# A change to a kernel

A Trainium2 kernel in Tile for eight cores. Each change is traced through the code before it is run; then its result is given, and at the end why.

## The inputs

From the reference program:

~~~python
D_MODEL = 1024
BATCH = 1
SEQ = 128
DEPTH = 1
DEC_BATCH = 1
DEC_SEQ = 512
PAST_LEN = 128
GRID_W = 64
EPS = 1e-6
FOURIER_GROUPS = 8
FOURIER_GROUP_DIM = 128
FOURIER_DIM = FOURIER_GROUPS * FOURIER_GROUP_DIM
D_INNER = 2 * D_MODEL
HEAD_DIM = 64
N_HEADS = D_INNER // HEAD_DIM
N_GROUPS = 4
HEADS_PER_GROUP = N_HEADS // N_GROUPS
D_STATE = 128
GN = N_GROUPS * D_STATE
CONV_DIM = D_INNER + 2 * GN
CONV_W = 5
CHUNK = 128
COL_Z = FOURIER_DIM
COL_XBC = COL_Z + D_INNER
COL_DT = COL_XBC + CONV_DIM
COL_GATE = COL_DT + 2 * N_HEADS
D_IN_PROJ = COL_GATE + 2 * D_MODEL
PEER_HEADS = 8
N_KEYS = 128
N_EXPERTS = N_KEYS * N_KEYS
D_KEY = 256
HALF_KEY = D_KEY // 2
TOPK = 16
TOKEN_BLOCK = 128
kernel_name = 'hybrid_fnet_ssd_peer_diffusion_step'
~~~

The reference program's inputs, by name, type and shape, before any split over the cores:

~~~text
x_prompt: bfloat16 [1, 128, 1024]
x_sample: bfloat16 [1, 512, 1024]
state_ssd: bfloat16 [1, 1, 2, 32, 64, 128]
c: bfloat16 [1, 1024]
c_ctx: bfloat16 [1024]
w_ada: bfloat16 [1, 1024, 6144]
b_ada: bfloat16 [1, 6144]
norm_mix_pre: bfloat16 [1, 1024]
norm_mix_post: bfloat16 [1, 1024]
norm_ffn_pre: bfloat16 [1, 1024]
norm_ffn_post: bfloat16 [1, 1024]
w_in: bfloat16 [1, 1024, 8256]
w_conv: bfloat16 [1, 5, 3072]
b_conv: bfloat16 [1, 3072]
a_log: bfloat16 [1, 2, 32]
dt_bias: bfloat16 [1, 2, 32]
d_skip: bfloat16 [1, 2, 32]
ssd_norm: bfloat16 [1, 2048]
w_fourier: bfloat16 [1, 1024, 1024]
w_ssd_out: bfloat16 [1, 2048, 1024]
w_out: bfloat16 [1, 1024, 1024]
peer_query: bfloat16 [1, 1024, 2048]
peer_sub_keys: bfloat16 [1, 8, 2, 128, 128]
peer_u: bfloat16 [1, 16384, 1024]
peer_v: bfloat16 [1, 16384, 1024]
~~~

## The kernel

This version passes the check below. Parts that the changes do not touch are left out, as marked.

~~~python
import numpy as np
import concourse.bass as bass
from concourse import mybir
from concourse.kernels.custom_comms.mesh import tile_mesh_allgather_device, tile_mesh_alltoall_device
F32 = mybir.dt.float32
FR = mybir.dt.float32r
BF = mybir.dt.bfloat16
F16 = mybir.dt.float16
U32 = mybir.dt.uint32
ACT = mybir.ActivationFunctionType
OP = mybir.AluOpType
AX = mybir.AxisListType
GROUPS = [list(range(8))]
ALL = ("core_a", "core_b", "hbm")
COL_Z, COL_XBC, COL_DT, COL_GATE = 1024, 3072, 6144, 6208
EPS = 1e-6
def input_shard_spec():
    return {
        "x_prompt": (None, ALL, None),
        "x_sample": (None, ALL, None),
        "state_ssd": (None, None, None, ALL, None, None),
        "w_ada": (None, None, ALL),
# ... lines 23 to 32 left out
def _tables():
    i = np.arange(128)
    T = {}
# ... lines 36 to 46 left out
    T["mask"] = np.stack([np.tile(mf, (1, 4)), np.tile(mb, (1, 4))], axis=1).astype(np.float16)
# ... lines 48 to 50 left out
    k = np.arange(512)
    ang = 2 * np.pi * (np.outer(k, k) % 512) / 512
    cs = np.stack([np.cos(ang), -np.sin(ang)], axis=0) / np.sqrt(512)
    T["c512"] = np.ascontiguousarray(cs.reshape(2, 4, 128, 512).transpose(2, 0, 1, 3)).astype(np.float16)
    omega = (1.0 / (np.float32(10000.0) ** (np.arange(256, dtype=np.float32) / np.float32(256)))).astype(np.float32)
    r = np.arange(8, dtype=np.float32)
    c = np.arange(64, dtype=np.float32)
    ar = (r[:, None] * omega).astype(np.float32).astype(np.float64)
    ac = (c[:, None] * omega).astype(np.float32).astype(np.float64)
    rows = np.concatenate([np.sin(ar), np.cos(ar)], axis=1).astype(np.float32)
    cols = np.concatenate([np.sin(ac), np.cos(ac)], axis=1).astype(np.float32)
    n = np.arange(512)
    T["perow"] = np.ascontiguousarray(rows[n // 64])
    T["pecol"] = np.ascontiguousarray(cols)
    T["iota"] = np.tile(np.arange(128, dtype=np.float32)[None], (128, 1))
    sel = np.zeros((128, 5, 80), dtype=np.float32)
    for rr in range(8):
        for p in range(16):
            for t in range(5):
                sel[rr * 16 + p, t, t * 16 + p] = 1.0
    T["sel"] = sel
    cond = np.zeros((128, 80), dtype=np.float32)
    cond[:, 16:] = 1.0
    T["condm"] = cond
    return T
def kernel(tc, ins, outs):
    nc = tc.nc
    V, S, G, PE = nc.vector, nc.scalar, nc.gpsimd, nc.tensor
    dma = nc.sync.dma_start
    T = {k: nc.inline_tensor(v, name="tab_" + k) for k, v in _tables().items()}
# ... lines 81 to 83 left out
    with tc.sbuf_pool(name="persist", bufs=1) as PP:
        ident = PP.tile([128, 128], F32, name="ident")
        identb = PP.tile([128, 128], BF, name="identb")
        identh = PP.tile([128, 128], F16, name="identh")
        eps = PP.tile([128, 1], F32, name="eps")
        onesr = PP.tile([128, 128], FR, name="onesr")
        onesf = PP.tile([128, 128], F32, name="onesf")
        selb = PP.tile([128, 5, 80], BF, name="selb")
        vecT = PP.tile([128, 64], F32, name="vecT")
        mall = PP.tile([128, 8, 12], F32, name="mall")
        wq = PP.tile([128, 8, 256], BF, name="wq")
        hst = PP.tile([128, 4, 128], BF, name="hst")
        keysT = PP.tile([128, 2, 128], BF, name="keysT")
        mhalf = PP.tile([128, 1], F32, name="mhalf")
        V.memset(mhalf[:], -0.5)
        def rsqrt(out, val, eps_, p, n, eng, lo=0):
            eng.tensor_scalar(out, val, eps_, None, op0=OP.add)
            e = mhalf[lo:lo + p] if n == 1 else mhalf[lo:lo + p].to_broadcast([p, n])
            G.tensor_tensor(out, out, e, op=OP.pow)
        W3 = tc.sbuf_pool(name="w3", bufs=1)
        W3p = W3.__enter__()
        xoT = W3p.tile([128, 8, 80], F32, name="xoT")
        wssd = W3p.tile([128, 16, 1024], BF, name="wssd")
        rA32 = W3p.tile([128, 8, 240], F32, name="rA")
        rC32 = W3p.tile([128, 8, 200], F32, name="rC")
# ... lines 109 to 112 left out
        rG = rC32[:, :, 0:160].rearrange("p r (u c) -> p r u c", u=2)
        PJg = tc.sbuf_pool(name="pj", bufs=1, reuse_waits="tile")
        PJ = PJg.__enter__()
        with tc.sbuf_pool(name="ph1", bufs=1, side="right") as P1:
            hA = PJ.tile([128, 8, 8, 80], F16, name="hA")
            hB = PJ.tile([128, 8, 8, 80], BF, name="hB")
            wx = PJ.tile([128, 8, 256], BF, name="wx")
            wz = PJ.tile([128, 8, 256], BF, name="wz")
            wBC = PJ.tile([128, 8, 2, 128], BF, name="wBC")
            wdt = PJ.tile([128, 8, 2, 4], BF, name="wdt")
            wfi = PJ.tile([128, 8, 128], BF, name="wfi")
            wg = PJ.tile([128, 8, 2, 128], BF, name="wg")
            hvec = P1.tile([128, 3, 8], F32, name="hvec")
            sA32 = P1.tile([128, 8, 240], F32, name="sA")
            sC32 = P1.tile([128, 8, 200], F32, name="sC")
# ... lines 128 to 132 left out
            with tc.sbuf_pool(name="ph0", bufs=1, side="right") as P0, tc.psum_pool(name="ps0", bufs=2) as Q0:
                adma = nc.scalar.dma_start
                crow = P0.tile([16, 128], BF, name="crow")
# ... lines 136 to 138 left out
                wada = P0.tile([128, 8, 768], BF, name="wada")
# ... lines 140 to 142 left out
                xob = P0.tile([80, 1024], BF, name="xob")
                peo = P0.tile([80, 1024], F32, name="peo")
# ... lines 145 to 149 left out
                vrA = P0.tile([14, 128], BF, name="vrA")
# ... lines 151 to 158 left out
                csil = P0.tile([16, 128], F32, name="csil")
                S.activation(csil[:], crow[:], ACT.Silu)
                chl = P0.tile([16, 2, 128], BF, name="chl")
                V.tensor_copy(chl[:, 0, :], csil[:])
                V.tensor_sub(chl[:, 1, :], csil[:], chl[:, 0, :])
                cps = Q0.tile([128, 2, 16], BF, name="cps", tag="small")
                for i in range(2):
                    PE.transpose(cps[:, i, :], chl[:, i, :], identb[0:16, 0:16])
                scT = P0.tile([128, 4, 8], BF, name="scT")
                V.tensor_copy(scT[:].rearrange("p a k -> p (a k)"), cps[:].rearrange("p i c -> p (i c)"))
                vpa = Q0.tile([128, 14], BF, name="vpa", tag="small")
                PE.transpose(vpa[:], vrA[:], identb[0:14, 0:14])
                V.tensor_copy(vecT[:, 0:14], vpa[:])
                mps = Q0.tile([128, 6, 4], F32, name="mps", tag="small")
# ... lines 173 to 176 left out
                m0 = P0.tile([128, 6, 2], F32, name="m0")
                mmy = P0.tile([128, 6, 2], F32, name="mmy")
# ... lines 179 to 183 left out
                A1 = P0.tile([128, 8, 2], F32, name="A1")
# ... lines 185 to 189 left out
                ss = P0.tile([80, 1], F32, name="ss")
                rstd = P0.tile([80, 1], F32, name="rstd")
                xo = P0.tile([80, 1024], F32, name="xo")
                xn = P0.tile([80, 1024], F32, name="xn")
                junk = P0.tile([80, 1024], BF, name="junk")
# ... lines 195 to 199 left out
                h32 = P0.tile([128, 8, 80], F32, name="h32")
                hsH = P0.tile([128, 8, 80], F16, name="hsH")
                hsL = P0.tile([128, 8, 80], BF, name="hsL")
                tp = Q0.tile([128, 2, 4, 128], F32, name="tp", tag="tp")
# ... lines 204 to 220 left out
                vrB = P0.tile([50, 128], BF, name="vrB")
                hv16 = P0.tile([128, 3, 8], BF, name="hv16")
# ... lines 223 to 244 left out
                xq = Q0.tile([128, 2, 4, 128], F32, name="xq", tag="tp")
# ... lines 246 to 249 left out
                vps = Q0.tile([128, 50], BF, name="vps", tag="small")
# ... lines 251 to 253 left out
            with tc.sbuf_pool(name="ph1b", bufs=1, side="right") as P2, tc.psum_pool(name="ps1", bufs=1) as Q1:
                def mm(shape=(128, 512), dt=F32):
                    return Q1.tile(list(shape), dt, name="mm", tag="mm", bufs=3)
                def pj(shape=(128, 512), dt=F32):
                    return Q1.tile(list(shape), dt, name="pj", tag="pj", bufs=2)
                def mm2(shape=(128, 512), dt=F32):
                    return Q1.tile(list(shape), dt, name="mm2", tag="mm2", bufs=3)
                tri = P2.tile([128, 4, 128], F16, name="tri")
                mask = P2.tile([128, 2, 512], F16, name="mask")
                cdsd = P2.tile([128, 256], F16, name="cdsd")
                c128 = P2.tile([128, 2, 128], F16, name="c128")
                c512 = P2.tile([128, 2, 4, 512], F16, name="c512", tag="b8")
                trif = P2.tile([128, 4, 128], F32, name="trif")
                dma(out=tri[:], in_=T["tri"][:])
                dma(out=mask[:], in_=T["mask"][:])
                h0 = P2.tile([128, 2, 2, 128], BF, name="h0")
# ... lines 270 to 277 left out
                kn = P2.tile([128, 2, 128], BF, name="kn")
# ... lines 279 to 281 left out
                segs = ((0, 128), (128, 512))
                def hseg(src, k, a):
                    return src[:, :, k, 0:16] if a == 0 else src[:, :, k, 16:80]
                def projT(w, evac, lo=True):
                    for a, n in segs:
                        ps = pj()
                        o = ps[:, 0:n].rearrange("p (r q) -> p r q", r=8)
                        for k in range(8):
                            PE.matmul(o, lhsT=w(k), rhs=hseg(hA, k, a), start=(k == 0), stop=(k == 7 and not lo))
                        for k in range(8):
                            if lo:
                                PE.matmul(o, lhsT=w(k), rhs=hseg(hB, k, a), start=False, stop=(k == 7))
                        evac(ps[:, 0:n], a, n)
                def own(X, t):
                    return X[:, :, ..., 0:16] if t == 0 else X[:, 2 * t - 2:2 * t, ..., 16:80]
                def sq_(ap, t):
                    return ap.rearrange("p (s q) -> p s q", q=16 if t == 0 else 64)
                def pcol(a):
                    return 2 if a == 0 else 134
                xs = P2.tile([128, 2, 640], F32, name="xs")
                for u in range(2):
                    xpad = P2.tile([128, 648], F32, name="xpad", tag="xpad", bufs=2)
# ... lines 304 to 307 left out
                    acc = P2.tile([128, 644], F32, name="acc", tag="acc", bufs=2)
# ... lines 309 to 321 left out
                BC = P2.tile([128, 2, 640], F16, name="BC")
                for u in range(2):
                    bpad = P2.tile([128, 648], F16, name="bpad", tag="bpad", bufs=1)
# ... lines 325 to 328 left out
                    dg = P2.tile([128, 5, 128], F16, name="dg", tag="dg", bufs=1)
# ... lines 330 to 337 left out
                zs = P2.tile([128, 5, 256], F32, name="zs")
                dps = mm2([128, 5, 8])
                for t in range(5):
                    q = 16 if t == 0 else 64
                    hz = P2.tile([128, 2, 8, 128], F16, name="hz", tag="hz", bufs=2)
# ... lines 343 to 353 left out
                dt = P2.tile([128, 5, 8], F32, name="dt")
                dtm = P2.tile([128, 5, 8], F32, name="dtm")
# ... lines 356 to 361 left out
                aexp = P2.tile([128, 8], F32, name="aexp")
                S.activation(aexp[:], hvec[:, 0, :], ACT.Exp)
                dA = P2.tile([128, 2, 5, 4], F32, name="dA")
# ... lines 365 to 375 left out
                ex = P2.tile([128, 6, 5, 4], F32, name="ex")
                S.activation(ex[:].rearrange("p a t h -> p (a t h)"), dec[:].rearrange("p a b -> p (a b)"), ACT.Exp)
                dte = P2.tile([128, 2, 5, 4], F32, name="dte")
                for d in range(2):
                    V.tensor_tensor(dte[:, d], ex[:, 2 + d], dt[:, :, 4 * d:4 * d + 4], op=OP.mult)
                dsum = P2.tile([128, 4], F32, name="dsum")
                V.tensor_add(dsum[:], hvec[:, 2, 0:4], hvec[:, 2, 4:8])
                ldt = P2.tile([128, 5, 8], F32, name="ldt")
                V.tensor_scalar(ldt[:], dt[:], 1e-30, None, op0=OP.max)
                S.activation(ldt[:], ldt[:], ACT.Ln)
                dA16 = P2.tile([128, 2, 5, 4], F16, name="dA16")
# ... lines 387 to 390 left out
                lnb = P2.tile([128, 2, 5, 4], F32, name="lnb")
# ... lines 392 to 394 left out
                for d in range(2):
# ... lines 396 to 398 left out
                    h = P2.tile([128, 4, 64], F32, name="hcur", tag=f"hcur{d}")
# ... lines 400 to 405 left out
                ysq = P2.tile([128, 5], F32, name="ysq")
                def ssd1(t):
# ... lines 408 to 410 left out
                    cb = P2.tile([128, 128], F16, name="cb", tag="cb", bufs=2)
                    S.copy(cb[:], cbp[:])
                    D = []
                    for d in range(2):
# ... lines 415 to 419 left out
                        De = P2.tile([128, 4, 128], F16, name="De", tag="De", bufs=4)
# ... lines 421 to 423 left out
                    M = P2.tile([128, 4, 128], F16, name="M", tag="M", bufs=4)
# ... lines 425 to 427 left out
                def ssd2(t, M):
# ... lines 429 to 432 left out
                    y = P2.tile([128, 256], F32, name="y", tag="y", bufs=3)
                    V.tensor_tensor(y[:], yp[:], Dx[:, t].rearrange("p h q -> p (h q)"), op=OP.add)
                    if t > 0:
# ... lines 436 to 438 left out
                        off = P2.tile([128, 2, 4, 64], F32, name="off", tag="off", bufs=2)
# ... lines 440 to 445 left out
                    jk = P2.tile([128, 256], BF, name="jk", tag="jk", bufs=1)
                    S.activation(jk[:], y[:], ACT.Square, accum_out=ysq[:, t:t + 1])
                    return y
                def ssd3(t, y):
# ... lines 450 to 453 left out
                    for u in range(2):
# ... lines 455 to 457 left out
                        y32 = P2.tile([128, 128], F32, name="y32", tag="y32", bufs=3)
# ... lines 459 to 463 left out
                x16 = P2.tile([128, 5, 256], F16, name="x16")
                Dx = P2.tile([128, 5, 4, 64], F32, name="Dx")
                Bt = P2.tile([128, 5, 128], F16, name="Bt")
                he = P2.tile([128, 2, 5, 256], F16, name="he")
                xd = P2.tile([128, 2, 5, 4, 64], F16, name="xd")
# ... lines 469 to 508 left out
                pf = P2.tile([128, 640], F16, name="pf")
                projT(lambda k: wfi[:, k, :], lambda ps, a, n: V.tensor_copy(pf[:, a:a + n], ps), lo=False)
                Y = P2.tile([128, 5, 256], F16, name="Y", tag="xpad", bufs=2)
# ... lines 512 to 525 left out
                for u in range(2):
                    def evg(ps, a, n, u=u):
                        g32 = P2.tile([128, 512], F32, name="g32", tag="g32", bufs=1)
                        S.activation(g32[:, 0:n], ps, ACT.Tanh, scale=0.5)
                        V.tensor_scalar(sG[:, :, u, 0:16] if a == 0 else sG[:, :, u, 16:80],
                                        g32[:, 0:n].rearrange("p (s q) -> p s q", s=8),
                                        0.5, 0.5, op0=OP.mult, op1=OP.add)
                    projT(lambda k: wg[:, k, u, :], evg)
                PJg.__exit__(None, None, None)
                W4g = tc.sbuf_pool(name="w4", bufs=1, reuse_waits="tile")
                W4 = W4g.__enter__()
                wfo = W4.tile([128, 8, 1024], BF, name="wfo")
                wout = W4.tile([128, 8, 1024], BF, name="wout")
                tile_mesh_alltoall_device(tc, rC32[:], sC32[:], replica_groups=GROUPS)
                G.tensor_copy(wfo[:, 0:1, 0:8], rC32[:, :, 0])
                S.copy(wout[:, 0:1, 0:8], rC32[:, :, 0])
                dma(out=wfo[:], in_=ins["w_fourier"][0].rearrange("(k p) d -> p k d", p=128))
                dma(out=wout[:], in_=ins["w_out"][0].rearrange("(k p) d -> p k d", p=128))
        RXg = tc.sbuf_pool(name="rx", bufs=1, side="right", reuse_waits="tile")
        RX = RXg.__enter__()
        G2t = RX.tile([80, 1024], F32, name="G2t")
        x1T = RX.tile([128, 8, 80], F32, name="x1T")
        x1t = RX.tile([80, 1024], F32, name="x1t")
        RBg = tc.sbuf_pool(name="rb", bufs=1, side="right", reuse_waits="tile")
        RB = RBg.__enter__()
        UT = RB.tile([128, 8, 2048], BF, name="UT")
        h2A = RB.tile([128, 8, 8, 80], F16, name="h2A")
        h2L = RB.tile([128, 8, 8, 80], BF, name="h2L")
        with tc.sbuf_pool(name="ph2", bufs=1, side="right", reuse_waits="tile") as P3, tc.psum_pool(name="ps2", bufs=1) as Q2:
            hsend = P3.tile([128, 8, 80], F16, name="hsend")
            hsl = P3.tile([128, 8, 80], BF, name="hsl")
            S2n = P3.tile([128, 8, 80], F32, name="S2n")
            A2n = P3.tile([128, 8, 80], F32, name="A2n")
            G1n = P3.tile([128, 8, 80], F32, name="G1n")
            gv = P3.tile([128, 2, 8, 2], F32, name="gv")
            for i, (base, vecs) in enumerate(((16, 14), (32, 22))):
                G.tensor_copy(gv[:, i], mv[:, base:base + 8, :])
                if i == 1:
                    G.tensor_tensor(gv[:, i], gv[:, i], onesf[:, 0:16].rearrange("p (a b) -> p a b", b=2), op=OP.add)
                G.tensor_tensor(gv[:, i], gv[:, i], vecT[:, vecs:vecs + 8].unsqueeze(2).to_broadcast([128, 8, 2]), op=OP.mult)
            for dst, src in ((G1n, gv[:, 0]), (A2n, gv[:, 1]), (S2n, mv[:, 24:32, :])):
                for c, (lo, hi) in enumerate(((0, 16), (16, 80))):
                    G.tensor_copy(dst[:, :, lo:hi], src[:, :, c:c + 1].to_broadcast([128, 8, hi - lo]))
            def dmaj():
                return Q2.tile([128, 2, 512], F32, name="dm", tag="dm", bufs=2)
            def vw(ps, half):
                return ps[:, half, 0:320].rearrange("p (k c) -> p k c", k=4)
            bp = dmaj()
# ... lines 574 to 584 left out
            rs = P3.tile([128, 80], F32, name="rs")
# ... lines 586 to 588 left out
            mg = P3.tile([128, 8, 80], F32, name="mg")
            mb_ = P3.tile([128, 8, 80], F32, name="mb_")
            mH = P3.tile([128, 8, 80], BF, name="mH")
            mL = P3.tile([128, 8, 80], BF, name="mL")
# ... lines 593 to 606 left out
            for m in (mH, mL):
                for kk in range(2):
                    for j in range(8):
                        o = xp_[:, j // 4, (j % 4) * 80:(j % 4) * 80 + 80]
                        for k in range(4 * kk, 4 * kk + 4):
                            PE.matmul(o, lhsT=wout[:, k, j * 128:(j + 1) * 128], rhs=m[:, k, :], start=(m is mH and k == 0 and j % 4 == 0),
                                      stop=(m is mL and k == 7), skip_group_check=True)
            for c in range(8):
                dma(out=wssd[:, 2 * c:2 * c + 2, :], in_=ins["peer_u"][0, c * 256:(c + 1) * 256, :].rearrange("(a p) d -> p a d", p=128))
            def turn(lo, hi, name, after, engines):
                idg = P3.tile([128, 128], BF, name="idg" + name)
                G.tensor_copy(idg[:, 0:1], after[:, 0, 0:1])
                G.tensor_copy(idg[:], identb[:])
                for e in range(lo, hi):
                    ps = Q2.tile([128, 8, 128], BF, name="ut", tag="ut", bufs=3)
                    for k in range(8):
                        PE.transpose(ps[:, k, :], wssd[:, e, k * 128:(k + 1) * 128], idg[:])
                    dst = UT[:, :, e * 128:(e + 1) * 128]
                    if engines == 2 and e % 2 == 0:
                        V.tensor_copy(dst, ps[:])
                    else:
                        S.copy(dst, ps[:])
            def norm(sq, name):
                sp = Q2.tile([128, 80], F32, name="sp", tag="sp", bufs=1)
                for k in range(8):
                    PE.matmul(sp[:], lhsT=onesr[:], rhs=sq[:, k, :], start=(k == 0), stop=(k == 7))
                r = P3.tile([128, 80], F32, name=name)
                S.activation(r[:], sp[:], ACT.Sqrt, bias=eps[:])
                V.reciprocal(r[:], r[:])
                return r
            sq = P3.tile([128, 8, 80], FR, name="sq")
# ... lines 638 to 650 left out
            sq2 = P3.tile([128, 8, 80], FR, name="sq2")
# ... lines 652 to 655 left out
            h32 = P3.tile([128, 8, 80], F32, name="h32")
            for E, ks in parts:
                n = ks.stop - ks.start
                E.tensor_tensor(h32[:, ks], x1T[:, ks], A2n[:, ks], op=OP.mult)
                E.tensor_tensor(h32[:, ks], h32[:, ks], r2[:].unsqueeze(1).to_broadcast([128, n, 80]), op=OP.mult)
                E.tensor_tensor(hsend[:, ks], h32[:, ks], S2n[:, ks], op=OP.add)
            tile_mesh_allgather_device(tc, h2A[:].rearrange("p r k c -> p r (k c)"), hsend[:].rearrange("p k c -> p (k c)"),
                                       "R p f -> S p R f", replica_groups=GROUPS)
            for E, ks in parts:
                E.tensor_tensor(h32[:, ks], h32[:, ks], S2n[:, ks], op=OP.add)
                E.tensor_tensor(hsl[:, ks], h32[:, ks], hsend[:, ks], op=OP.subtract)
            tile_mesh_allgather_device(tc, h2L[:].rearrange("p r k c -> p r (k c)"), hsl[:].rearrange("p k c -> p (k c)"),
                                       "R p f -> S p R f", replica_groups=GROUPS, stream="lo")
            turn(6, 16, "c", hsl, 2)
        W4g.__exit__(None, None, None)
        W3.__exit__(None, None, None)
        with tc.sbuf_pool(name="ph3", bufs=1, reuse_waits="tile") as P4:
            iotf = P4.tile([128, 128], F32, name="iotf")
            dma(out=iotf[:], in_=T["iota"][:])
            iotr = P4.tile([128, 128, 16], BF, name="iotr")
            rank = P4.tile([128, 16, 16], BF, name="rank")
            G.tensor_copy(rank[:], iotf[:, 0:16].unsqueeze(2).to_broadcast([128, 16, 16]))
            G.tensor_copy(iotr[:], iotf[:].unsqueeze(2).to_broadcast([128, 128, 16]))
            expo = P4.tile([128, 1], F32, name="expo")
            G.memset(expo[:], float(np.e))
            self32 = P4.tile([128, 5, 80], F32, name="self32")
            dma(out=self32[:], in_=T["sel"][:])
            V.tensor_copy(selb[:], self32[:])
            Vx = P4.tile([128, 16, 1024], BF, name="Vx")
            V.tensor_copy(Vx[:, 0:16:4, 0:1], h2L[:, 0:4, 0, 0:1])
            for c in range(4):
                dma(out=Vx[:, c * 4:(c + 1) * 4, :], in_=ins["peer_v"][0, c * 512:(c + 1) * 512, :].rearrange("(a p) d -> p a d", p=128))
            Gall = P4.tile([128, 5, 16, 8, 16], BF, name="Gall")
            picks = P4.tile([128, 5, 48], BF, name="picks")
            pk = P4.tile([128, 5, 3, 16], BF, name="pk")
            RH = (0, 4)
            with tc.psum_pool(name="ps3", bufs=1) as Q3:
                qps = {}
                def query(t, n):
                    if n == 0:
                        qps[t] = Q3.tile([128, 2, 128], F32, name="qp", tag="qp", bufs=2)
                    hh = (h2A, h2L)[n]
                    for i in range(2):
                        for k in range(8):
                            PE.matmul(qps[t][:, i, :].rearrange("p (r q) -> p r q", q=16), lhsT=wq[:, k, i * 128:(i + 1) * 128],
                                      rhs=hh[:, :, k, 16 * t:16 * t + 16], start=(n == 0 and k == 0 and i == 0), stop=(n == 1 and k == 7),
                                      skip_group_check=True)
                def route1(t):
                    if t == 0:
# ... lines 705 to 708 left out
                    qH = P4.tile([128, 2, 128], BF, name="qH", tag="qH", bufs=2)
                    qL = P4.tile([128, 2, 128], BF, name="qL", tag="qL", bufs=2)
# ... lines 711 to 714 left out
                    sp = Q3.tile([128, 2, 128], F32, name="sp", tag="s", bufs=2)
# ... lines 716 to 718 left out
                    s = P4.tile([128, 2, 128], F32, name="s", tag="s", bufs=2)
                    S.copy(s[:], sp[:])
                    s2 = P4.tile([128, 2, 128], F32, name="s2", tag="s2", bufs=2)
                    v16 = P4.tile([128, 2, 16], F32, name="v16", tag="v16", bufs=2)
                    i16 = P4.tile([128, 2, 16], U32, name="i16", tag="i16", bufs=2)
# ... lines 724 to 727 left out
                    cand = P4.tile([128, 16, 16], F32, name="cand", tag="cand", bufs=2)
                    cand2 = P4.tile([128, 256], F32, name="cand2", tag="cand2", bufs=2)
# ... lines 730 to 732 left out
                    top = P4.tile([128, 16], F32, name="top", tag="top", bufs=2)
                    pos = P4.tile([128, 16], U32, name="pos", tag="pos", bufs=2)
# ... lines 735 to 739 left out
                    rr = P4.tile([128, 2, 16], U32, name="rr", tag="rr", bufs=2)
                    V.tensor_scalar(rr[:, 0, :], pos[:], 4, None, op0=OP.logical_shift_right)
                    V.tensor_scalar(rr[:, 1, :], pos[:], 15, None, op0=OP.bitwise_and)
                    rf = P4.tile([128, 2, 16], BF, name="rf", tag="rf", bufs=2)
                    fi = P4.tile([128, 2, 16], BF, name="fi", tag="fi", bufs=2)
# ... lines 745 to 749 left out
                    eq = P4.tile([128, 2, 16, 16], BF, name="eq", tag="eq", bufs=2)
# ... lines 751 to 753 left out
                    e16 = P4.tile([128, 16], F32, name="e16", tag="e16", bufs=2)
# ... lines 755 to 757 left out
                def route2(t, eq, e16):
                    V.tensor_reduce(picks[:, t, 0:32].rearrange("p (a b) -> p a b", a=2), eq[:].rearrange("p i r k -> p i k r"), axis=AX.X, op=OP.max)
                    nm = P4.tile([128, 2], F32, name="nm", tag="nm", bufs=2)
                    V.tensor_reduce(nm[:, 0:1], e16[:], axis=AX.X, op=OP.add)
                    V.reciprocal(nm[:, 1:2], nm[:, 0:1])
                    V.tensor_scalar(picks[:, t, 32:48], e16[:], nm[:, 1:2], None, op0=OP.mult)
                    rp = P4.tile([16, 3, 8, 16], BF, name="rp", tag="rp", bufs=2)
                    tile_mesh_alltoall_device(tc, rp[:], picks[:, t].rearrange("p (v k) -> p v k", v=3), "R (S p) a k -> S p a R k", replica_groups=GROUPS, stream="pk")
                    pkp = Q3.tile([128, 3, 16], BF, name="pkp", tag="s", bufs=2)
                    for v in range(3):
                        PE.transpose(pkp[:, v, :], rp[:, v].rearrange("p r k -> p (r k)"), identb[0:16, 0:16])
                    S.copy(pk[:, t], pkp[:])
                Wrs = []
                def experts(t):
                    Ws = P4.tile([128, 8, 16, 16], BF, name="Ws", tag="ws", bufs=2)
                    Wr = P4.tile([128, 8, 16, 16], BF, name="Wr", tag="wr", bufs=5)
                    Wrs.append(Wr)
                    bh = P4.tile([128, 128, 16], BF, name="bh", tag="bh", bufs=2)
                    ah = P4.tile([128, 128, 16], BF, name="ah", tag="ah", bufs=2)
                    def bc(v):
                        return pk[:, t, v, :].unsqueeze(1).to_broadcast([128, 128, 16])
                    V.tensor_tensor(ah[:], iotr[:], bc(0), op=OP.is_equal)
                    V.tensor_tensor(ah[:], ah[:], bc(2), op=OP.mult)
                    V.tensor_tensor(bh[:], iotr[:], bc(1), op=OP.is_equal)
                    for j0 in range(0, 16, 4):
                        wp = Q3.tile([128, 4, 128], F32, name="wp", tag="wp", bufs=2)
                        for j in range(j0, j0 + 4):
                            PE.matmul(wp[:, j - j0, :], lhsT=bh[:, :, j], rhs=ah[:, :, j], start=True, stop=True)
                        S.copy(Ws[:, :, :, j0:j0 + 4].rearrange("p s i j -> p (s i) j"), wp[:].rearrange("p j c -> p c j"))
                    tile_mesh_alltoall_device(tc, Wr[:].rearrange("p r i j -> p r (i j)"), Ws[:].rearrange("p s i j -> p s (i j)"), replica_groups=GROUPS)
                pend = {}
                for t in range(5):
# ... lines 790 to 792 left out
                    if t >= 2:
                        experts(t - 2)
                route2(4, *pend[4])
                experts(3)
                G2v = P4.tile([128, 8, 2], F32, name="G2v")
                G2n = P4.tile([128, 8, 80], F32, name="G2n")
                G.tensor_tensor(G2v[:], mv[:, 40:48, :], vecT[:, 30:38].unsqueeze(2).to_broadcast([128, 8, 2]), op=OP.mult)
                for c, (lo, hi) in enumerate(((0, 16), (16, 80))):
                    G.tensor_copy(G2n[:, :, lo:hi], G2v[:, :, c:c + 1].to_broadcast([128, 8, hi - lo]))
                for src, dst in ((G2n, G2t), (x1T, x1t)):
                    for kk in range(2):
                        gp = Q3.tile([80, 4, 128], F32, name="gp", tag="qp", bufs=2)
                        for k in range(4):
                            PE.transpose(gp[:, k, :], src[:, 4 * kk + k, :], ident[:])
                        S.copy(dst[:, kk * 512:(kk + 1) * 512], gp[:].rearrange("p k c -> p (k c)"))
                ov = outs[2][0, 0].rearrange("d (r u h) p n -> d u (h p) r n", r=8, u=2)
                for d in range(2):
                    rst = P4.tile([128, 8, 2, 128], BF, name="rst", tag="rst", bufs=1)
                    tile_mesh_allgather_device(tc, rst[:].rearrange("p r a n -> p r (a n)"), hst[:, 2 * d:2 * d + 2].rearrange("p a n -> p (a n)"),
                                               "R p f -> S p R f", replica_groups=GROUPS, stream="st")
                    for u in range(2):
                        dma(out=ov[d, u], in_=rst[:, :, u, :])
                for e in range(16):
                    for r0 in RH:
                        hp = Q3.tile([128, 4, 80], F32, name="hp", tag="hp", bufs=2)
                        for k in range(8):
                            PE.matmul(hp[:], lhsT=UT[:, k, e * 128:(e + 1) * 128], rhs=h2A[:, r0:r0 + 4, k, :], start=(k == 0), stop=(k == 7))
                        for r in range(2):
                            S.activation(Gall[:, :, e, r0 + 2 * r:r0 + 2 * r + 2, :].rearrange("p t r q -> p r t q"),
                                         hp[:, 2 * r:2 * r + 2].rearrange("p r (t q) -> p r t q", t=5), ACT.Gelu_apprx_tanh)
                RBg.__exit__(None, None, None)
                with tc.sbuf_pool(name="ph5", bufs=1, side="right", reuse_waits="tile") as P5:
                    rO = P5.tile([128, 5, 1024], BF, name="rO")
                    ry = P5.tile([80, 8, 1024], BF, name="ry")
                    yo = P5.tile([80, 1024], F32, name="yo")
                    yb = P5.tile([80, 1024], BF, name="yb")
                    fs = P4.tile([80, 4], F32, name="fs")
                    jk = P5.tile([80, 1024], BF, name="jk4")
                    ysv = outs[1][0].rearrange("(r q) d -> q r d", r=8)
                    def finish(ts, lo, hi):
                        fp = [Q3.tile([80, 512], F32, name="fp", tag=tg, bufs=2) for tg in ("wp", "s")]
                        for h in range(2):
                            for t in ts:
                                PE.matmul(fp[h][0:hi, :], lhsT=selb[:, t, 0:hi], rhs=rO[:, t, h * 512:(h + 1) * 512], start=(t == ts[0]), stop=(t == ts[-1]))
                        for h in range(2):
                            S.activation(jk[lo:hi, 512 * h:512 * h + 512], fp[h][lo:hi], ACT.Square, scale=1.0 / 32, accum_out=fs[lo:hi, h:h + 1])
                        for h in range(2):
                            cs_ = slice(512 * h, 512 * h + 512)
                            V.tensor_tensor(yo[lo:hi, cs_], fp[h][lo:hi], G2t[lo:hi, cs_], op=OP.mult)
                        V.tensor_tensor(fs[lo:hi, 0:1], fs[lo:hi, 0:1], fs[lo:hi, 1:2], op=OP.add)
                        rsqrt(fs[lo:hi, 2:3], fs[lo:hi, 0:1], EPS, hi - lo, 1, G, lo)
                        for h in range(2):
                            cs_ = slice(512 * h, 512 * h + 512)
                            V.scalar_tensor_tensor(yb[lo:hi, cs_], yo[lo:hi, cs_], fs[lo:hi, 2:3], x1t[lo:hi, cs_], op0=OP.mult, op1=OP.add)
                        tile_mesh_allgather_device(tc, ry[lo:hi], yb[lo:hi], "R p f -> S p R f", replica_groups=GROUPS, stream="fin")
                        if lo == 0:
                            dma(out=outs[0][0].rearrange("(r p) d -> p r d", r=8), in_=ry[0:16])
                            dma(out=ysv[0:hi - 16], in_=ry[16:hi])
                        else:
                            dma(out=ysv[lo - 16:hi - 16], in_=ry[lo:hi])
                    for t in range(5):
                        Pm = P5.tile([128, 16, 8, 16], BF, name="Pm", tag="Pm", bufs=2)
                        for e in range(0, 16, 8):
                            V.tensor_tensor(Pm[:, e:e + 8].rearrange("p e r q -> p r e q"), Gall[:, t, e:e + 8].rearrange("p e r q -> p r e q"),
                                            Wrs[t][:, :, e:e + 8, :], op=OP.mult)
                        so = P5.tile([128, 1024], BF, name="so", tag="so", bufs=2)
                        op_ = [Q3.tile([128, 512], F32, name="op", tag=tg, bufs=2) for tg in ("qp", "hp")]
                        for e in range(16):
                            if t == 4 and e == 4:
                                finish((0, 1, 2, 3), 0, 64)
                            lt = Pm[:, e].rearrange("p r q -> p (r q)")
                            for h in range(2):
                                PE.matmul(op_[h][:], lhsT=lt, rhs=Vx[:, e, h * 512:(h + 1) * 512], start=(e == 0), stop=(e == 15))
                        S.copy(so[:, 0:512], op_[0][:])
                        V.tensor_copy(so[:, 512:1024], op_[1][:])
                        tile_mesh_alltoall_device(tc, rO[:, t, :], so[:], "R (S p) f -> S (R p) f", replica_groups=GROUPS)
                        if t == 0:
                            experts(4)
                    finish((4,), 64, 80)
        RXg.__exit__(None, None, None)
~~~

## The check

Each version is built for the chip and then run in the instruction-level simulator with its race detector on. The run must end, and the outputs must be finite and agree with the reference within bounds. A version can fail by a data race, a semaphore race, a deadlock, NaN or inf, wrong values, a read of memory that it has not written, or a refusal by the build. The simulator fills memory that was never written with NaN and refuses most reads of bytes that still belong to an earlier tile. Tile gives a tile its slot at its first write; tiles of one tag take their slots in the order in which the code first writes them, while other ready work may be reordered; a deadlock over slots is found when the kernel is built.

## Change 1, to the kernel above

~~~diff
--- before.py
+++ after.py
@@ -63,11 +63,11 @@
     T["perow"] = np.ascontiguousarray(rows[n // 64])
     T["pecol"] = np.ascontiguousarray(cols)
     T["iota"] = np.tile(np.arange(128, dtype=np.float32)[None], (128, 1))
-    sel = np.zeros((128, 5, 80), dtype=np.float32)
+    sel = np.zeros((128, 5, 96), dtype=np.float32)
     for rr in range(8):
         for p in range(16):
             for t in range(5):
-                sel[rr * 16 + p, t, t * 16 + p] = 1.0
+                sel[rr * 16 + p, t, (t * 16 if t < 3 else t * 16 + 16) + p] = 1.0
     T["sel"] = sel
     cond = np.zeros((128, 80), dtype=np.float32)
     cond[:, 16:] = 1.0
@@ -88,7 +88,7 @@
         eps = PP.tile([128, 1], F32, name="eps")
         onesr = PP.tile([128, 128], FR, name="onesr")
         onesf = PP.tile([128, 128], F32, name="onesf")
-        selb = PP.tile([128, 5, 80], BF, name="selb")
+        selb = PP.tile([128, 5, 96], BF, name="selb")
         vecT = PP.tile([128, 64], F32, name="vecT")
         mall = PP.tile([128, 8, 12], F32, name="mall")
         wq = PP.tile([128, 8, 256], BF, name="wq")
@@ -543,15 +543,15 @@
                 dma(out=wout[:], in_=ins["w_out"][0].rearrange("(k p) d -> p k d", p=128))
         RXg = tc.sbuf_pool(name="rx", bufs=1, side="right", reuse_waits="tile")
         RX = RXg.__enter__()
-        G2t = RX.tile([80, 1024], F32, name="G2t")
+        G2t = RX.tile([96, 1024], F32, name="G2t")
         x1T = RX.tile([128, 8, 80], F32, name="x1T")
-        x1t = RX.tile([80, 1024], F32, name="x1t")
+        x1t = RX.tile([96, 1024], F32, name="x1t")
         RBg = tc.sbuf_pool(name="rb", bufs=1, side="right", reuse_waits="tile")
         RB = RBg.__enter__()
         UT = RB.tile([128, 8, 2048], BF, name="UT")
         h2A = RB.tile([128, 8, 8, 80], F16, name="h2A")
         h2L = RB.tile([128, 8, 8, 80], BF, name="h2L")
-        with tc.sbuf_pool(name="ph2", bufs=1, side="right", reuse_waits="tile") as P3, tc.psum_pool(name="ps2", bufs=1) as Q2:
+        with tc.sbuf_pool(name="ph2", bufs=1, side="right", reuse_waits="tile") as P3, tc.psum_pool(name="ps2", bufs=1, reuse_waits="tile") as Q2:
             hsend = P3.tile([128, 8, 80], F16, name="hsend")
             hsl = P3.tile([128, 8, 80], BF, name="hsl")
             S2n = P3.tile([128, 8, 80], F32, name="S2n")
@@ -622,7 +622,7 @@
                     for k in range(8):
                         PE.transpose(ps[:, k, :], wssd[:, e, k * 128:(k + 1) * 128], idg[:])
                     dst = UT[:, :, e * 128:(e + 1) * 128]
-                    if engines == 2 and e % 2 == 0:
+                    if engines == 2 and e % 5 in (1, 3, 4):
                         V.tensor_copy(dst, ps[:])
                     else:
                         S.copy(dst, ps[:])
@@ -666,7 +666,7 @@
                 E.tensor_tensor(hsl[:, ks], h32[:, ks], hsend[:, ks], op=OP.subtract)
             tile_mesh_allgather_device(tc, h2L[:].rearrange("p r k c -> p r (k c)"), hsl[:].rearrange("p k c -> p (k c)"),
                                        "R p f -> S p R f", replica_groups=GROUPS, stream="lo")
-            turn(6, 16, "c", hsl, 2)
+            turn(6, 16, "c", hsend, 2)
         W4g.__exit__(None, None, None)
         W3.__exit__(None, None, None)
         with tc.sbuf_pool(name="ph3", bufs=1, reuse_waits="tile") as P4:
@@ -678,7 +678,7 @@
             G.tensor_copy(iotr[:], iotf[:].unsqueeze(2).to_broadcast([128, 128, 16]))
             expo = P4.tile([128, 1], F32, name="expo")
             G.memset(expo[:], float(np.e))
-            self32 = P4.tile([128, 5, 80], F32, name="self32")
+            self32 = P4.tile([128, 5, 96], F32, name="self32")
             dma(out=self32[:], in_=T["sel"][:])
             V.tensor_copy(selb[:], self32[:])
             Vx = P4.tile([128, 16, 1024], BF, name="Vx")
@@ -689,7 +689,7 @@
             picks = P4.tile([128, 5, 48], BF, name="picks")
             pk = P4.tile([128, 5, 3, 16], BF, name="pk")
             RH = (0, 4)
-            with tc.psum_pool(name="ps3", bufs=1) as Q3:
+            with tc.psum_pool(name="ps3", bufs=1, reuse_waits="tile") as Q3:
                 qps = {}
                 def query(t, n):
                     if n == 0:
@@ -795,13 +795,17 @@
                 route2(4, *pend[4])
                 experts(3)
                 G2v = P4.tile([128, 8, 2], F32, name="G2v")
-                G2n = P4.tile([128, 8, 80], F32, name="G2n")
+                G2n = P4.tile([128, 8, 96], F32, name="G2n")
+                x1p = P4.tile([128, 8, 96], F32, name="x1p")
                 G.tensor_tensor(G2v[:], mv[:, 40:48, :], vecT[:, 30:38].unsqueeze(2).to_broadcast([128, 8, 2]), op=OP.mult)
-                for c, (lo, hi) in enumerate(((0, 16), (16, 80))):
+                for c, (lo, hi) in enumerate(((0, 16), (16, 96))):
                     G.tensor_copy(G2n[:, :, lo:hi], G2v[:, :, c:c + 1].to_broadcast([128, 8, hi - lo]))
-                for src, dst in ((G2n, G2t), (x1T, x1t)):
+                G.tensor_copy(x1p[:, :, 0:48], x1T[:, :, 0:48])
+                G.memset(x1p[:, :, 48:64], 0.0)
+                G.tensor_copy(x1p[:, :, 64:96], x1T[:, :, 48:80])
+                for src, dst in ((G2n, G2t), (x1p, x1t)):
                     for kk in range(2):
-                        gp = Q3.tile([80, 4, 128], F32, name="gp", tag="qp", bufs=2)
+                        gp = Q3.tile([96, 4, 128], F32, name="gp", tag="s", bufs=2)
                         for k in range(4):
                             PE.transpose(gp[:, k, :], src[:, 4 * kk + k, :], ident[:])
                         S.copy(dst[:, kk * 512:(kk + 1) * 512], gp[:].rearrange("p k c -> p (k c)"))
@@ -823,14 +827,14 @@
                 RBg.__exit__(None, None, None)
                 with tc.sbuf_pool(name="ph5", bufs=1, side="right", reuse_waits="tile") as P5:
                     rO = P5.tile([128, 5, 1024], BF, name="rO")
-                    ry = P5.tile([80, 8, 1024], BF, name="ry")
-                    yo = P5.tile([80, 1024], F32, name="yo")
-                    yb = P5.tile([80, 1024], BF, name="yb")
-                    fs = P4.tile([80, 4], F32, name="fs")
-                    jk = P5.tile([80, 1024], BF, name="jk4")
+                    ry = P5.tile([96, 8, 1024], BF, name="ry")
+                    yo = P5.tile([96, 1024], F32, name="yo")
+                    yb = P5.tile([96, 1024], BF, name="yb")
+                    fs = P4.tile([96, 4], F32, name="fs")
+                    jk = P5.tile([96, 1024], BF, name="jk4")
                     ysv = outs[1][0].rearrange("(r q) d -> q r d", r=8)
                     def finish(ts, lo, hi):
-                        fp = [Q3.tile([80, 512], F32, name="fp", tag=tg, bufs=2) for tg in ("wp", "s")]
+                        fp = [Q3.tile([96, 512], F32, name="fp", tag=tg, bufs=2) for tg in ("wp", "s")]
                         for h in range(2):
                             for t in ts:
                                 PE.matmul(fp[h][0:hi, :], lhsT=selb[:, t, 0:hi], rhs=rO[:, t, h * 512:(h + 1) * 512], start=(t == ts[0]), stop=(t == ts[-1]))
@@ -839,8 +843,8 @@
                         for h in range(2):
                             cs_ = slice(512 * h, 512 * h + 512)
                             V.tensor_tensor(yo[lo:hi, cs_], fp[h][lo:hi], G2t[lo:hi, cs_], op=OP.mult)
-                        V.tensor_tensor(fs[lo:hi, 0:1], fs[lo:hi, 0:1], fs[lo:hi, 1:2], op=OP.add)
-                        rsqrt(fs[lo:hi, 2:3], fs[lo:hi, 0:1], EPS, hi - lo, 1, G, lo)
+                        G.scalar_tensor_tensor(fs[lo:hi, 2:3], fs[lo:hi, 0:1], EPS, fs[lo:hi, 1:2], op0=OP.add, op1=OP.add)
+                        G.tensor_tensor(fs[lo:hi, 2:3], fs[lo:hi, 2:3], mhalf[lo:hi], op=OP.pow)
                         for h in range(2):
                             cs_ = slice(512 * h, 512 * h + 512)
                             V.scalar_tensor_tensor(yb[lo:hi, cs_], yo[lo:hi, cs_], fs[lo:hi, 2:3], x1t[lo:hi, cs_], op0=OP.mult, op1=OP.add)
@@ -849,7 +853,7 @@
                             dma(out=outs[0][0].rearrange("(r p) d -> p r d", r=8), in_=ry[0:16])
                             dma(out=ysv[0:hi - 16], in_=ry[16:hi])
                         else:
-                            dma(out=ysv[lo - 16:hi - 16], in_=ry[lo:hi])
+                            dma(out=ysv[32:64], in_=ry[lo:hi])
                     for t in range(5):
                         Pm = P5.tile([128, 16, 8, 16], BF, name="Pm", tag="Pm", bufs=2)
                         for e in range(0, 16, 8):
@@ -858,8 +862,8 @@
                         so = P5.tile([128, 1024], BF, name="so", tag="so", bufs=2)
                         op_ = [Q3.tile([128, 512], F32, name="op", tag=tg, bufs=2) for tg in ("qp", "hp")]
                         for e in range(16):
-                            if t == 4 and e == 4:
-                                finish((0, 1, 2, 3), 0, 64)
+                            if t == 4 and e == 2:
+                                finish((0, 1, 2), 0, 48)
                             lt = Pm[:, e].rearrange("p r q -> p (r q)")
                             for h in range(2):
                                 PE.matmul(op_[h][:], lhsT=lt, rhs=Vx[:, e, h * 512:(h + 1) * 512], start=(e == 0), stop=(e == 15))
@@ -868,5 +872,5 @@
                         tile_mesh_alltoall_device(tc, rO[:, t, :], so[:], "R (S p) f -> S (R p) f", replica_groups=GROUPS)
                         if t == 0:
                             experts(4)
-                    finish((4,), 64, 80)
+                    finish((3, 4), 64, 96)
         RXg.__exit__(None, None, None)
~~~

### Trace

1. The hunks, in order.
- `_tables`: `sel` becomes `(128, 5, 96)`; column is `t*16+p` for t<3 and `t*16+16+p` for t=3,4.
- `selb` 80 to 96 columns.
- `G2t`, `x1t` 80 to 96 partitions.
- `ps2` and, further on, `ps3` get `reuse_waits="tile"`: all their PSUM banks.
- `turn`: evacuation goes to V for `e % 5 in (1, 3, 4)`; tag "ut".
- `turn(6, 16, "c", hsend, 2)`: the `after` tile changes.
- `self32` to 96 columns.
- `G2n` to 96; new `x1p`; `gp` is `[96,4,128]`, tag "qp" becomes "s".
- `ry, yo, yb, fs, jk, fp` to 96 partitions.
- `finish`: an add and `rsqrt` become `G.scalar_tensor_tensor` and `G.tensor_tensor` pow on `fs`.
- Last output DMA goes to `ysv[32:64]`.
- `finish` calls become `((0,1,2),0,48)` at e==2 and `((3,4),64,96)`.

2. Row map. t=0 fills columns 0..15, t=2 columns 32..47, t=3 gives 48+16=64..79, t=4 gives 64+16=80..95. Columns 48..63 stay zero. The DMA `self32[:]` from `T["sel"]` is [128,5,96] on both sides, and `V.tensor_copy(selb[:], self32[:])` matches. First finish uses `selb[:, t, 0:48]` into `fp[h][0:48]`; second uses `selb[:, t, 0:96]` into `fp[h][0:96]`. Each of the three or two matmuls has M equal to the output rows, with `start` on `ts[0]` and `stop` on `ts[-1]`. For t=3,4, rows 64..95 receive the two token groups.

3. Do residual and gain rows follow the same map? `x1p[:, :, 0:48]` takes x1T columns 0..47, 48:64 is zero, and 64:96 takes x1T 48:80. Row 64 is token 48, the first of t=3; row 95 is token 79. The three pieces cover all 96 columns, so no transpose reads unwritten bytes. `G2n` is written 0:16 and 16:96, the latter broadcasting the sample column. Rows 0..15 are prompt, as in `outs[0]`. All 96 columns are defined and correctly placed.

4. Output rows. First: `ry[0:16]` to outs[0], and `ry[16:48]` to `ysv[0:hi - 16]` = `ysv[0:32]`, 32 rows each. Second: `ry[64:96]`, 32 rows, to `ysv[32:64]`. Row 64 is sample row 48-16=32. Together 64 sample rows, each written once. Had the old expression stayed it would have given 48:80; the hunk replaces it.

5. Are rows 48..63 of `ry, yb, yo, fs, jk` read unwritten? Every access to them inside `finish` lies within `lo:hi`, that is 0:48 or 64:96, and `ry[lo:hi]` is the gather destination. `x1t` and `G2t` rows 48..63 are written but not used. No unwritten read arises. Start partitions are 0 and 64, both quadrant starts.

6. PSUM sizes and tags. `gp` is 4*128*4 = 2048 bytes, one bank. Q3 holds qp 2, s 2, wp 2, hp 2: 8 banks, unchanged. Tag "s" order: `sp` and `pkp` of five blocks, the four `gp`, then the two `fp[1]`. `gp` number 3 needs number 1 evacuated by `S.copy(dst...)`, which depends on nothing later. `gp` 1 and 2 need the last earlier "s" tiles released, `pkp` of route2(4) being read by `S.copy(pk[:, t], pkp[:])`. In "qp", `op_[0]` now follows the query tiles, whose readers lie in route1 (left out) but precede. No slot cycle.

7. Could the earlier first `finish` stall the t=4 accumulation? At e=2, `op_` of t=4 occupies one slot of qp and one of hp with e=0,1 issued. `fp` uses wp and s. Its matmuls wait on `rO[:, 0..2]`, filled by alltoalls issued in t=0..2, none depending on t=4. For wp, experts(4) ran at t=0, and its `wp` tiles are emptied by `S.copy`. Different banks from the open `op_` group, so the `start` clear, which the Trainium skill's PSUM page limits to the bank and written quadrants, leaves `op_` alone. The second finish takes the second slots of wp and s.

8. `reuse_waits="tile"` on PSUM pools: can a Q3 tile overwrite a Q2 bank in use? ps2 is dm 2x2 banks, ut 3, sp 1 = 8, so ps3 covers the same banks. The option is already used on SBUF pools such as `P4` over closed pools, and makes a new tile wait on the old tiles beneath it. Q2's readers are all earlier in code (last the `turn` copies), and Tile generates the waits. A Q3 tile thus waits for the `ut`, `dm` or `sp` reader below it; no reader of Q2 depends on Q3. The printed lines do not show whether `psum_pool` accepts the keyword; a modest risk stays open.

9. `turn` with `hsend`. `G.tensor_copy(idg[:, 0:1], after[:, 0, 0:1])` only delays; `G.tensor_copy(idg[:], identb[:])` overwrites it. hsend is F16, written by `E.tensor_tensor(hsend[:, ks], ...)` before. Values are unchanged; transposes start earlier, while `wssd` loads are tracked. UT and wssd lie in distinct open pools. Evacuation runs e=6 V, 7 S, 8 V, 9 V, 10 S, 11 V ... 15 S; each e gets exactly one copy, V or S, both able to read PSUM, and three "ut" slots rotate.

10. The `fs` arithmetic. S writes `fs[lo:hi, h:h+1]` for h=0,1 via `accum_out`. Then column 2 = (col0 + EPS) + col1, then pow by `mhalf[lo:hi]` = -0.5. Before: (col0+col1)+EPS; only rounding differs. All operands are [P,1] in SBUF, so the no-PSUM rule for GPSIMD holds. Is `scalar_tensor_tensor` legal on G? The Trainium skill does not say; the kernel shows it on V only, and `tensor_tensor` with pow on G. This is a second build risk. The Pool read-after-write of column 2 stays on the same partitions, hence the same Q7 core, and Tile tracks it too. V then reads `fs[..., 2:3]` after G through a tracked dependency.

11. Space. New bytes per partition: selb 160, self32 320, G2n 512, x1p 3072; partition growth costs nothing. At ph3: persist about 9344, P4 about 131968, RX 10752, RB 53248: about 205300 against about 208 KiB, about 7 KiB spare. ph5 (47104) fits in RB's freed 53248. The ph1 peak, near 206000, grows by 160 only.

12. Neighbours of the new G work: `x1p` reads x1T, complete since ph2 and still live in RX. The PE reads `x1p` instead of x1T, after tracked G writes. No transfer loses a wait; the removed V add only fed the removed `rsqrt`.

13. Weighing: no race, slot cycle or value fault was found. The riskiest new access is rows 64..95 of `fp`, closed by the `sel` column formula with `x1p[:, :, 64:96]` and `ysv[32:64]`. What remains is build acceptance of `G.scalar_tensor_tensor` and of the PSUM keyword. The forecast is a pass, with a refusal by the build as the main alternative.

Verdict before the run: it passes the check (chance of passing: 80 in 100).

### Result

The version was refused by the build.

~~~text
ValueError: I-3362: Engine Pool is invalid for TensorScalarPtr instruction. Must be DVE. A scalar_tensor_tensor runs only on the Vector engine (DVE), and the compiler refuses the program. Use nc.vector.scalar_tensor_tensor
~~~

## Trying a fix

Step 10 of the trace left this open as a build risk, and it is the fault: I-3362 names Pool for a TensorScalarPtr, which is `G.scalar_tensor_tensor(fs[lo:hi, 2:3], ...)` in `finish`. The message allows only DVE, so that one instruction moves to `V`; the pow stays on `G`.

~~~diff
--- before.py
+++ after.py
@@ -844,5 +844,5 @@
                             cs_ = slice(512 * h, 512 * h + 512)
                             V.tensor_tensor(yo[lo:hi, cs_], fp[h][lo:hi], G2t[lo:hi, cs_], op=OP.mult)
-                        G.scalar_tensor_tensor(fs[lo:hi, 2:3], fs[lo:hi, 0:1], EPS, fs[lo:hi, 1:2], op0=OP.add, op1=OP.add)
+                        V.scalar_tensor_tensor(fs[lo:hi, 2:3], fs[lo:hi, 0:1], EPS, fs[lo:hi, 1:2], op0=OP.add, op1=OP.add)
                         G.tensor_tensor(fs[lo:hi, 2:3], fs[lo:hi, 2:3], mhalf[lo:hi], op=OP.pow)
                         for h in range(2):
~~~

The kernel already issues `V.scalar_tensor_tensor` in the same function, and the pow on `G` was accepted before through `rsqrt`. Operands, sizes and start partitions 0 and 64 do not change, and Tile orders V, G and V over `fs`. No slot or byte is added. The refusal may have hidden a second fault, in the `reuse_waits` keyword on the PSUM pools, in the space total or in a race; that is the remaining risk. Chance of passing: 82 in 100.

The patched version passed the check.

The pass confirms that the engine of this one call was the fault, and that the build accepts `reuse_waits="tile"` on both PSUM pools; the patched version was not run on a chip. The patch cures the refusal. It gives up only the move of the `fs` addition to Pool: the single fused instruction and the Pool pow stay. No other printed line issues `scalar_tensor_tensor` on `G`.

## Why change 1 failed

The deciding rule comes from the build's message: `scalar_tensor_tensor` exists on the Vector engine alone. No order of events, slot or size matters; the engine prefix decides. Before the change the one printed call, in `finish`, carried `V.`, and the `fs` arithmetic on `G` used only `tensor_scalar` and `tensor_tensor`, both of which had passed.

On a chip. The build refuses this version, so no program exists and nothing reaches a chip.

The trace in hindsight. Step 10 reached the line and asked whether `scalar_tensor_tensor` is legal on G, and step 13 still forecast a pass, which the verdict put at 80 in 100, with this engine move as one of two open build risks. The printed code gave a warning, not a proof: `scalar_tensor_tensor` stood on V alone, while `rsqrt` used `eng.tensor_scalar` plus a Pool `tensor_tensor`, so only that split form was known to build on G.

The other doubt, the PSUM keyword of step 8, is settled by the patched version, which keeps it on both pools and passes. The pass also agrees with the slot reasoning of steps 6 and 7, which had no part in the refusal. The arithmetic in step 10 holds: the old `rsqrt` added EPS last, the new line adds it first.

To carry over. When a change moves an instruction to another engine, check that this very instruction exists there; for `scalar_tensor_tensor` the build accepts only the Vector engine, so a Pool call is refused whatever its operands.
